# A change to a kernel

A Trainium2 kernel in raw Bass. Each change is traced through the code before it is run; then its result is given, and at the end why.

## The inputs

From the reference program:

~~~python
D_MODEL = 1024
BATCH = 1
SEQ = 256
DEPTH = 2
HEAD_DIM = 64
ROT_DIM = HEAD_DIM // 4
ROPE_THETA = 500000.0
EPS = 1e-6
Q_BLOCK = 128
A_HEADS = 4
IDX_HEADS = 8
IDX_DIM = 64
INDEX_TOPK = 256
B_HEADS = 4
MOBA_BLOCK = 256
MOBA_TOPK = 3
MOBA_Q_CHUNK = 16
C_HEADS = 4
C_VDIM = 2 * HEAD_DIM
D_FF = 2816
WIDTH_A = A_HEADS * HEAD_DIM
WIDTH_B = B_HEADS * HEAD_DIM
WIDTH_C = C_HEADS * C_VDIM
MIX_WIDTH = WIDTH_A + WIDTH_B + WIDTH_C
IN_SPLITS = (A_HEADS * HEAD_DIM, HEAD_DIM, HEAD_DIM, IDX_HEADS * IDX_DIM, IDX_DIM, IDX_HEADS,
             B_HEADS * HEAD_DIM, B_HEADS * HEAD_DIM, B_HEADS * HEAD_DIM,
             C_HEADS * 2 * HEAD_DIM, C_HEADS * 2 * HEAD_DIM, C_HEADS * C_VDIM,
             D_MODEL, D_MODEL, D_MODEL)
IN_WIDTH = sum(IN_SPLITS)
SSD_EXPAND = 2
SSD_D_INNER = SSD_EXPAND * D_MODEL
SSD_HEAD_DIM = 64
SSD_HEADS = SSD_D_INNER // SSD_HEAD_DIM
SSD_GROUPS = 4
SSD_HPG = SSD_HEADS // SSD_GROUPS
SSD_STATE = 128
SSD_CONV = 4
SSD_CHUNK = 128
def setup_inputs(seed=0):
    out = dict(first_inputs(seed))
    for name, value in second_inputs(seed + 1).items():
        if name != "x":
            out[name + "_2"] = value
    return out
def setup_inputs(seed=0):
    import zlib
    import numpy as np
    out = dict(_drawn_inputs(seed))
    spreads = {}
    factors = {'diff_subln_g': 3.215,
     'ln_ffn1_2': 5.673,
     'ln_mix_2': 3.231,
     'conv_b_2': 4.037,
     'ssd_norm_2': 19.364,
     'q_lora_norm_2': 8.0,
     'kv_lora_norm_2': 8.0,
     'q_norm_2': 8.0,
     'k_norm_2': 8.0,
     'ln_ffn2_2': 6.806,
     'd_skip_2': 8.0}
    for name, (base, spread) in spreads.items():
        noise = np.random.default_rng([zlib.crc32(name.encode()), seed]).standard_normal(out[name].shape)
        drawn = base * np.exp(spread * noise) if base else spread * noise
        out[name] = __import__('jax').numpy.asarray(drawn.astype(out[name].dtype))
    for name, factor in factors.items():
        out[name] = (out[name] * factor).astype(out[name].dtype)
    return out
~~~

## The kernel

This version passes the check below. Parts that the changes do not touch are left out, as marked.

~~~python
import math
import numpy as np
import concourse.bass as bass
from concourse import mybir
from contextlib import ExitStack
F32 = mybir.dt.float32
I32 = mybir.dt.int32
ALU = mybir.AluOpType
ACT = mybir.ActivationFunctionType
AX = mybir.AxisListType
P = 128
SEQ, D, DEPTH, FF = 256, 1024, 2, 2816
TT = SEQ // P
KD = D // P
KF = FF // P
# ... lines 16 to 18 left out
RAW, SPLIT, CHUNK = 3, 3, 2048
R32 = mybir.dt.float32r
HD = 64
# ... lines 22 to 36 left out
C_ID, C_TRI, C_MASK, C_KEEP, C_FREQ, C_END = 0, 128, 256, 384, 512, 552
# ... lines 38 to 51 left out
def build_program(nc, t, out):
    ctx = ExitStack()
    with ctx:
        def sb(name, shape, dt=F32):
            return ctx.enter_context(nc.sbuf_tensor(name, shape, dt))
        sems = []
        def sem(name):
            s = ctx.enter_context(nc.semaphore(name))
            sems.append(s)
            return s
        x = sb("x", [P, TT, D])
        h_hi = sb("h_hi", [P, KD, SEQ], R32)
        h_lo = sb("h_lo", [P, KD, SEQ], R32)
# ... lines 65 to 71 left out
        rows = sb("rows", [P, 2, P])
        cols = sb("cols", [P, 2, P])
        vecs = sb("vecs", [P, 800])
        junk = sb("junk", [P, D])
        stat = sb("stat", [P, 256])
# ... lines 77 to 80 left out
        psum = ctx.enter_context(nc.psum_tensor("banks", [P, 8, 512], F32))
# ... lines 82 to 84 left out
        ident, tri = const[:, C_ID:C_TRI], const[:, C_TRI:C_MASK]
# ... lines 86 to 89 left out
        landed = [sem(f"landed{i}") for i in range(RAW)]
        hi_made = sem("hi_made")
        lo_made = {"V": sem("lo_by_vector"), "G": sem("lo_by_gpsimd")}
        chunk_read = sem("chunk_read")
        filled = [sem(f"filled{i}") for i in range(8)]
        bank_read = [sem(f"bank_read{i}") for i in range(8)]
        params = sem("params")
        first_gains = sem("first_gains")
        v_step = sem("v_step")
        squares = sem("squares")
        rstd_made = sem("rstd_made")
        scores_made = sem("scores_made")
        probs_made = sem("probs_made")
        mixed_made = sem("mixed_made")
        io = sem("io")
        laid = sem("laid")
        rope_args = sem("rope_args")
        rope_sines = sem("rope_sines")
        gates_done = sem("gates_done")
        params2 = sem("params2")
        conv_sums = sem("conv_sums")
        convolved = sem("convolved")
        x_weighed = sem("x_weighed")
        segments = sem("segments")
        decays = sem("decays")
        maps_made = sem("maps_made")
# ... lines 116 to 121 stand in the diff
        assert numbers == list(range(numbers[0], numbers[0] + len(numbers)))
        def clear_all():
            nc.sync.sem_clear(range(numbers[0], numbers[-1] + 1))
            nc.all_engine_barrier()
        class Chain:
            def __init__(self, eng, s):
                self.eng, self.s, self.n = eng, s, 0
            def link(self, ins):
                self.n += 1
                ins.then_inc(self.s, 1)
                self.eng.wait_ge(self.s, self.n)
            def link_read(self, ins, read):
                ins.then_inc(read[0], 1)
                self.eng.wait_ge(*read)
        class Banks:
            def __init__(self, makers):
                self.n, self.at, self.next = [0] * 8, {}, {"g": 0, "a": 0}
                self.makers = makers
# ... lines 140 to 145 stand in the diff
                    bank = self.next[pool] + (0 if pool == "g" else 4)
                    self.next[pool] = (self.next[pool] + 1) % 4
                if self.n[bank]:
                    pe.wait_ge(bank_read[bank], self.n[bank])
                self.n[bank] += 1
                assert name not in self.at, name
                self.at[name] = bank, self.n[bank], len(self.through)
                return psum[:, bank, :], filled[bank]
            def was_read(self, eng, name):
                eng.wait_ge(bank_read[self.at[name][0]], self.at[name][1])
            def was_filled(self, eng, name):
                eng.wait_ge(filled[self.at[name][0]], self.at[name][1])
        def group(w, l, kt, c0, n):
            kc = CHUNK // n if kt * n > CHUNK else kt
            kc = {5: 4, 10: 8}.get(kc, kc)
            rows_ = w[l].rearrange("o (k p) n -> p (o k) n", p=P)
            return [(rows_[:, k:k + kc, c0:c0 + n], kc, n) for k in range(0, kt, kc)]
        def stream(sp, banks, chunks, vectors):
            for c, (src, kc, n) in enumerate(chunks):
                if 0 <= c - 5 < len(vectors):
                    to, small, done = vectors[c - 5]
                    sp.dma_start(to, small).then_inc(done, 16)
                if c >= RAW:
                    sp.wait_ge(*banks.lo[c - RAW])
                sp.dma_start(raw[:, c % RAW, 0:kc * n].rearrange("p (k n) -> p k n", n=n),
                             src).then_inc(landed[c % RAW], 16)
        def second_parts(eng, banks, chunks, c):
            _, kc, n = chunks[c]
            eng.wait_ge(hi_made, c + 1)
            eng.tensor_tensor(w_lo[:, c % SPLIT, 0:kc * n], raw[:, c % RAW, 0:kc * n],
                              w_hi[:, c % SPLIT, 0:kc * n].bitcast(F32), ALU.subtract).then_inc(banks.lo[c][0], 1)
# ... lines 177 to 180 left out
        class Split:
# ... lines 182 to 184 left out
            def upto(self, last):
                while self.c <= min(last, len(self.chunks) - 1):
                    c = self.c
                    _, kc, n = self.chunks[c]
                    if self.first:
                        self.eng.wait_ge(landed[c % RAW], 16 * (c // RAW + 1))
                        if c >= SPLIT:
                            self.eng.wait_ge(*self.banks.through[c - SPLIT])
                        self.eng.activation(w_hi[:, c % SPLIT, 0:kc * n], raw[:, c % RAW, 0:kc * n],
                                            ACT.Copy).then_inc(hi_made, 1)
# ... lines 195 to 197 left out
            def read(self, name):
                bank, n, c = self.banks.at[name]
                self.upto(c + self.ahead)
                self.eng.wait_ge(filled[bank], n)
                return psum[:, bank, :], (bank_read[bank], n)
# ... lines 203 to 207 left out
            def was_read(self, name):
                self.before(name)
                self.banks.was_read(self.eng, name)
        def take(pe, banks, chunks):
            c = banks.chunks
            banks.chunks += 1
            _, kc, n = chunks[c]
            pe.wait_ge(*banks.lo[c])
            view = lambda w: w[:, c % SPLIT, 0:kc * n].rearrange("p (k n) -> p k n", n=n)
            return view(w_hi), view(w_lo), kc, n
        def mul(pe, ps, lhs, rhs, first, last):
            (ah, al), (bh, bl) = lhs, rhs
            pe.matmul(ps, al, bh, start=first, stop=False)
            pe.matmul(ps, ah, bl, start=False, stop=False)
            return pe.matmul(ps, ah, bh, start=False, stop=last)
        def chunk_done(banks, mm, name):
            if name:
                bank, n, c = banks.at[name]
                mm.then_inc(filled[bank], 1)
                banks.through.append((filled[bank], n))
                banks.at[name] = bank, n, len(banks.through)
            else:
# ... lines 230 to 236 stand in the diff
                if k0 == 0:
                    ps = [banks.begin(pe, f"{name}.{i}")[0] for i in range(TT)]
                for i in range(TT):
                    for k in range(kc):
                        if ready and i == 0:
                            ready(k0 + k)
                        tok = slice(i * P, (i + 1) * P)
                        mm = mul(pe, ps[i][:, 0:n], (lhs[0][:, k0 + k, tok], lhs[1][:, k0 + k, tok]),
                                 (wh[:, k, :], wl[:, k, :]), k0 + k == 0, k0 + k == kt - 1)
                    if i < TT - 1 and k0 + kc == kt:
# ... lines 247 to 252 stand in the diff
                chunk_done(banks, mm, f"{name}.{TT - 1}" if k0 == kt else None)
                yield
# ... lines 255 to 281 stand in the diff
            for a, tile in enumerate(tiles):
                for i in range(TT):
                    n = tile(i).shape[1]
                    mm = pe.transpose(ps[0:n, a * SEQ + i * P:a * SEQ + (i + 1) * P], tile(i), ident)
            mm.then_inc(done, 1)
        def split_turned(sp_, v, name, hi, lo, k, gain=None):
            ps, read = sp_.read(name)
            dve = sp_.eng
            if gain is None:
                o = lambda d: d[:, k:k + 2, :].rearrange("p a b -> p (a b)")
                v.link(dve.tensor_copy(o(hi), ps))
                dve.tensor_tensor(o(lo), ps, o(hi).bitcast(F32), ALU.subtract).then_inc(read[0], 1)
            else:
                for a in range(2):
                    v.link(dve.tensor_scalar(hi[:, k + a, :], ps[:, a * SEQ:(a + 1) * SEQ], gain(k + a), None, ALU.mult))
                for a in range(2):
# ... lines 298 to 317 stand in the diff
            v.link(dve.tensor_scalar(hv, ss, scale, EPS, ALU.mult, ALU.add))
            v.link(dve.tensor_scalar(out_.bitcast(I32), hv.bitcast(I32), -0.5, 1597463007.0, ALU.mult, ALU.add))
            v.link(dve.tensor_scalar(hv, hv, -0.5, None, ALU.mult))
            for _ in range(3):
                v.link(dve.tensor_tensor(y2, out_, out_, ALU.mult))
                v.link(dve.tensor_tensor(y2, y2, hv, ALU.mult))
# ... lines 324 to 342 stand in the diff
                    banks.was_read(pe, f"hT{n}.{k // 2}")
            return ready
        FG = [(c0, min(512, FF - c0)) for c0 in range(0, FF, 512)]
        act_hi = place("act_hi", 0, KF, SEQ, dt=R32)
        act_lo = place("act_lo", KF * SEQ, KF, SEQ, dt=R32)
        sg = place("sg", 2 * KF * SEQ, 2, TT, 512)
        act_tok = place("act_tok", 2 * KF * SEQ + 2048, 2, TT, 512)
        def ffn_chunks(gate, up, down, l, first):
            (g, gc), (u, uc) = gate, up
            found = []
            for c0, n in FG:
                found += group(g, l, KD, gc + c0, n) + group(u, l, KD, uc + c0, n)
            if first:
# ... lines 356 to 363 stand in the diff
                    if q == 0:
                        for i in range(TT):
                            banks.was_read(pe, f"up{f}.{j}.{i}")
# ... lines 367 to 373 stand in the diff
            late = len(FG) - 1
            def ready(k):
                if k % 2 == 0 and k < 4 * late:
# ... lines 377 to 383 stand in the diff
        def ffn_act(spa, banks, f, n):
            act = spa.eng
            spa.before(f"hT{n}.3")
            act.wait_ge(rstd_made, n + 1)
            for j, (c0, width) in enumerate(FG):
                for i in range(TT):
                    ps, read = spa.read(f"gate{f}.{j}.{i}")
                    if j >= 2:
                        spa.was_read(f"up{f}.{j - 2}.{i}")
                    act.activation(sg[:, j % 2, i, 0:width], ps[:, 0:width], ACT.Silu,
                                   scale=rstd[:, i:i + 1]).then_inc(read[0], 1)
# ... lines 395 to 421 left out
        def scores_pe(pe, banks, s, step):
            for u, pairs in enumerate(step.maps):
                ps, done = banks.begin(pe, f"sc{s}.{u}", bank=4 + u)
                for m, (q, k) in enumerate(pairs):
                    mm = pe.matmul(ps[:, 0:step.keys], q[:, step.i * P:(step.i + 1) * P],
                                   k[:, 0:step.keys], start=m == 0, stop=m == len(pairs) - 1)
                mm.then_inc(done, 1)
        def turn_pe(pe, banks, s, step):
# ... lines 430 to 433 left out
            ps, done = banks.begin(pe, f"tp{s}", bank=6)
            for u in range(len(step.values)):
                for j in range(step.i + 1):
                    mm = pe.transpose(ps[:, u * SEQ + j * P:u * SEQ + (j + 1) * P],
                                      bufs.p[:, s % 2, u, j * P:(j + 1) * P], ident)
            mm.then_inc(done, 1)
        def values_pe(pe, banks, s, step):
            banks.was_read(pe, f"tp{s}")
            ps, done = banks.begin(pe, f"pv{s}", bank=7)
            for u, value in enumerate(step.values):
                for j in range(step.i + 1):
                    rhs = value(j)
                    n = rhs.shape[1]
                    mm = pe.matmul(ps[:, u * n:(u + 1) * n], bufs.pT[:, s % 2, u, j * P:(j + 1) * P], rhs,
                                   start=j == 0, stop=j == step.i)
            mm.then_inc(done, 1)
        def scores_dve(spv, v, banks, s, step):
            dve = spv.eng
            to = bufs.p[:, s % 2, :, 0:step.keys]
            for u in range(2):
# ... lines 454 to 456 left out
                dve.scalar_tensor_tensor(to[:, u, :], ps[:, 0:step.keys], step.scale, step.bias,
                                         ALU.mult, ALU.add).then_inc(read[0], 1)
            for u in range(2):
                banks.was_read(dve, f"sc{s}.{u}")
            dve.tensor_reduce(soft[:, s, 0:2], to, AX.X, ALU.max, negate=True).then_inc(scores_made, 1)
        def probs_act(spa, s, step):
# ... lines 463 to 465 left out
            for u in range(2):
                to = bufs.p[:, s % 2, u, 0:step.keys]
                ins = act.activation(to, to, ACT.Exp, bias=soft[:, s, u:u + 1], accum_out=soft[:, s, 2 + u:3 + u])
            ins.then_inc(probs_made, 1)
        def mixed_dve(spv, v, s, step):
# ... lines 471 to 473 left out
            if step.combined:
# ... lines 475 to 477 left out
                dve.scalar_tensor_tensor(a, b, soft[:, s, 6:7], a, ALU.mult, ALU.add).then_inc(mixed_made, 1)
        def turned_act(spa, banks, s, step):
# ... lines 480 to 483 left out
            spa.eng.activation(bufs.pT[:, s % 2, 0:n, 0:step.keys],
                               ps.rearrange("p (u k) -> p u k", u=2)[:, 0:n, 0:step.keys], ACT.Copy).then_inc(read[0], 1)
        def values_dve(spv, banks, s, step):
            ps, read = spv.read(f"pv{s}")
            for u, to in enumerate(step.to):
                n = to.shape[1]
                ins = spv.eng.tensor_scalar(to, ps[:, u * n:(u + 1) * n], soft[:, s, 4 + u:5 + u], None, ALU.mult)
            ins.then_inc(read[0], 1)
# ... lines 492 to 502 left out
        def rotate(v, x1, x2, to1, to2, nh, half, f0, tmp):
# ... lines 504 to 506 left out
            for n, (a, b) in enumerate(((x1, c), (x2, s), (x2, c), (x1, s))):
                ins = dve.tensor_tensor(tmp[n], a, b, ALU.mult)
                v.n += 1
                ins.then_inc(v_step, 1)
# ... lines 511 to 513 left out
        def copied(eng, to, ps, i, read):
            return eng.activation(to, ps, ACT.Copy, scale=rstd[:, i:i + 1]).then_inc(read[0], 1)
# ... lines 516 to 577 left out
        QK = ([columns(QA), columns(QA + P), lambda i: twice[:, 0, i, :], lambda i: twice[:, 1, i, :]]
              + [columns(QI + P * j) for j in range(4)] + [columns(QB + P * j) for j in range(4)]
              + [columns(QC + P * j) for j in range(8)])
# ... lines 581 to 589 stand in the diff
            for j in range(3):
                main(j)
            for j in range(4):
                turn_qk(j, 1)
            main(3)
            for j in range(4):
                banks.was_read(pe, f"tr{j}")
            for i in range(TT):
                for p in range(4):
                    for u in range(2):
                        ps, done = banks.begin(pe, f"ix{i}{p}{u}", bank=4 + 2 * (p % 2) + u)
                        pe.matmul(ps[:, 0:(i + 1) * P], qk(4 + p, HD * u)[:, i * P:(i + 1) * P],
                                  qk(3, HD * u)[:, 0:(i + 1) * P], start=True, stop=True).then_inc(done, 1)
# ... lines 603 to 630 left out
            def ready(first):
                def wait(k):
                    if k % 2 == 0:
                        banks.was_read(pe, f"oT{(first + k) // 2}")
                return wait
            o = lambda k: (o_hi[:, k:k + 4, :], o_lo[:, k:k + 4, :])
            finish(deep(pe, banks, chunks, "ya", o(0), 2, 0, ready(0)))
            finish(deep(pe, banks, chunks, "yb", o(2), 2, 4, ready(2)))
            pe.wait_ge(laid, 4)
            for j in (2, 3):
                turn_o(j, j - 2)
            finish(deep(pe, banks, chunks, "yc", o(4), 4, 0, ready(4)))
            pe.wait_ge(merged_made, 1)
# ... lines 644 to 650 stand in the diff
                c0, n = MG[j]
                for i in range(TT):
                    ps, read = spa.read(f"pj{j}.{i}")
                    copied(act, proj[:, i, c0:c0 + n], ps[:, 0:n], i, read)
            def turned(js):
                for j in js:
                    ps, read = spa.read(f"tr{j}")
                    act.activation(qkT[:, 2 * j:2 * j + 2, :].rearrange("p a b -> p (a b)"), ps, ACT.Copy).then_inc(read[0], 1)
            def gate(j):
# ... lines 660 to 666 left out
            act.activation(stat[:, 10:12], stat[:, 10:12], ACT.Exp).then_inc(act_vec, 1)
# ... lines 668 to 842 left out
        m2_hi = place("m2_hi", 14528, KD, SEQ, dt=R32)
        m2_lo = place("m2_lo", 16576, KD, SEQ, dt=R32)
# ... lines 845 to 857 left out
        XB = (4, 5, 0, 1, 2, 3)
# ... lines 859 to 881 left out
        def rows2(l):
            found = []
            for m, r0, name in ((0, 8, "ln_mix_2"), (0, 16, "ln_ffn2_2"), (0, 24, "conv_w_2"),
# ... lines 885 to 887 left out
                found.append((rows[r0:r0 + src.shape[0], m, :], src, params))
# ... lines 889 to 897 left out
                                      [o2[:, i, P * (2 * p + u):P * (2 * p + u + 1)] for u in range(2)],
                                      SQ2, causal(i)))
            return found
# ... lines 901 to 908 stand in the diff
                        for i in range(TT):
                            banks.was_read(pe, f"xb{p}.{i}")
                    turn(pe, banks, f"xbT{p}.{q}", [lambda i, k=k: xbc_tok[:, p % 2, i, k * P:(k + 1) * P]
                                                    for k in (2 * q, 2 * q + 1)])
            def turn_x(g):
                pe.wait_ge(convolved, g + 3)
                for j in range(TT):
                    ps, done = banks.begin(pe, f"xs{g}{j}", "a")
                    for k in range(4):
                        mm = pe.transpose(ps[:, k * P:(k + 1) * P], xbcT[:, 4 * g + k, j * P:(j + 1) * P], ident)
                    mm.then_inc(done, 1)
            for p in range(6):
# ... lines 921 to 923 left out
                if p == 2:
                    pe.wait_ge(laid, 1)
                    ps, done = banks.begin(pe, "acum", "a")
                    for j in range(TT):
                        pe.matmul(ps[:, 32 * j:32 * j + 32], tri, dta[:, j, :], start=True, stop=True)
                    pe.matmul(ps[:, 64:96], ones[:, :], dta[:, 0, :], start=True, stop=True).then_inc(done, 1)
                if p == 4:
                    pe.wait_ge(convolved, 2)
                    for j in range(TT):
                        ps, done = banks.begin(pe, f"cb{j}", "a")
                        for g in range(GROUPS):
                            tok = slice(j * P, (j + 1) * P)
                            mm = pe.matmul(ps[:, g * P:(g + 1) * P], xbcT[:, 16 + g, tok], xbcT[:, 20 + g, tok],
                                           start=True, stop=True)
                        mm.then_inc(done, 1)
                    ps, done = banks.begin(pe, "Bt", "a")
                    for g in range(GROUPS):
                        mm = pe.transpose(ps[:, g * P:(g + 1) * P], xbcT[:, 16 + g, 0:P], ident)
                    mm.then_inc(done, 1)
# ... lines 943 to 947 left out
            def state_of(g):
# ... lines 949 to 951 left out
                ps, done = banks.begin(pe, f"st{g}", "a")
                pe.matmul(ps, B_tok[:, g * P:(g + 1) * P], x_state[:, g % 2, :], start=True, stop=True).then_inc(done, 1)
            def off_of(g):
                banks.was_read(pe, f"st{g}")
                ps, done = banks.begin(pe, f"of{g}", "a")
                pe.matmul(ps, xbcT[:, 20 + g, P:SEQ], state[:, g % 2, :], start=True, stop=True).then_inc(done, 1)
# ... lines 958 to 976 left out
            for s in range(n + 2):
                if s < n:
                    g, j, hh = SCAN[s]
                    ps, done = banks.begin(pe, f"R{s}", bank=4 + s % 2)
                    for q in range(4):
                        head = 8 * g + 4 * hh + q
                        mm = pe.matmul(ps[:, q * P:(q + 1) * P], dta[:, j, head:head + 1].broadcast_to([P, P]), tri,
                                       start=True, stop=True)
                    mm.then_inc(done, 1)
# ... lines 986 to 990 left out
                if s >= 2:
                    g, j, hh = SCAN[s - 2]
                    pe.wait_ge(maps_made, s - 1)
                    ps, done = banks.begin(pe, f"dg{s - 2}", bank=6 + s % 2)
                    for q in range(4):
                        c0 = HD * (8 * g + 4 * hh + q)
                        mm = pe.matmul(ps[:, q * HD:(q + 1) * HD], maps_of(s - 2)[:, q, :], xdt[:, j, c0:c0 + HD],
                                       start=True, stop=True)
                    mm.then_inc(done, 1)
# ... lines 1000 to 1010 left out
            finish(deep(pe, banks, chunks, "so", (y_hi, y_lo), KI2,
                        ready=lambda k: banks.was_read(pe, f"yT{k // 2}")))
# ... lines 1013 to 1024 left out
            for s in range(STEPS2 + 2):
                if s < STEPS2:
                    scores_pe(pe, banks, s, steps[s])
                    if s % 2 == 0:
                        next(gate_steps[s // 2])
                    else:
                        finish(gate_steps[s // 2])
# ... lines 1032 to 1035 left out
            for s in (STEPS2 - 2, STEPS2 - 1):
                banks.was_read(pe, f"pv{s}")
            for j in range(4):
                turn(pe, banks, f"oT{j}", [lambda i, k=k: o2[:, i, k * P:(k + 1) * P] for k in (2 * j, 2 * j + 1)])
            finish(deep(pe, banks, chunks, "ym", (o2_hi, o2_lo), KD, ready=lambda k: banks.was_read(pe, f"oT{k // 2}")))
# ... lines 1041 to 1047 stand in the diff
                spa.before(f"xbT{j}.1")
                act.wait_ge(conv_sums, j + 1)
                to = xbcT[:, 4 * XB[j]:4 * XB[j] + 4, :].rearrange("p a b -> p (a b)")
                act.activation(to, to, ACT.Silu).then_inc(convolved, 1)
# ... lines 1052 to 1056 left out
            narrow("m0", 0, 512)
            act.wait_ge(vec_act, 1)
            act.activation(decay[:, 0, 0, 0:64], decay[:, 0, 0, 0:64], ACT.Exp, scale=-1.0)
            act.activation(ALOG, ALOG, ACT.Exp).then_inc(act_vec, 1)
            for p in range(6):
# ... lines 1062 to 1071 left out
                if p == 4:
                    ps, read = spa.read("Bt")
                    act.activation(B_tok[:, :], ps, ACT.Copy).then_inc(read[0], 1)
# ... lines 1075 to 1077 left out
            for g in range(GROUPS):
# ... lines 1079 to 1081 left out
                act.activation(state[:, g % 2, :], ps, ACT.Copy).then_inc(read[0], 1)
# ... lines 1083 to 1093 left out
            for j in range(3):
# ... lines 1095 to 1097 left out
                act.activation(q2[:, 0, 512 * j:512 * j + 512], ps, ACT.Copy, scale=rstd_q[:, 0:1]).then_inc(read[0], 1)
            spa.before("uq2.1")
            act.wait_ge(gated, 4)
            for i in range(TT):
                for half in range(2):
                    act.wait_ge(squares, 4 + 2 * i + half)
                    act.activation(junk[:, :], y[:, i, D * half:D * half + D], ACT.Square,
                                   accum_out=stat[:, 144 + 2 * i + half:145 + 2 * i + half]).then_inc(squares, 1)
            for j in range(4):
                ps, read = spa.read(f"kv{j}.0")
                act.activation(kv2[:, 0, 512 * j:512 * j + 512], ps, ACT.Copy, scale=rstd_kv[:, 0:1]).then_inc(read[0], 1)
            for m, to in enumerate((qT2, kT2)):
                for p in range(6):
                    ps, read = spa.read(f"qk{m}{p}")
                    act.activation(to[:, 2 * p:2 * p + 2, :].rearrange("p a b -> p (a b)"), ps, ACT.Copy).then_inc(read[0], 1)
# ... lines 1113 to 1128 left out
        def z_silu(spa, banks, z):
            for i in range(TT):
# ... lines 1131 to 1133 left out
                spa.eng.activation(xdt[:, i, 512 * z:512 * z + 512], ps, ACT.Silu, scale=rstd[:, i:i + 1]).then_inc(read[0], 1)
        def mix2_dve(spv, v, banks):
# ... lines 1136 to 1272 left out
            dve.wait_ge(squares, 8)
# ... lines 1274 to 1343 left out
        with nc.Block() as block:
# ... lines 1345 to 1352 left out
            def _(act):
                act.wait_ge(rope_args, 1)
                act.activation(rope[:, 1, :, :].rearrange("p a b -> p (a b)"), ang, ACT.Sin).then_inc(rope_sines, 1)
                act.activation(sn, ang, ACT.Sin, scale=0.5).then_inc(rope_sines, 1)
            @block.vector
            def _(dve):
# ... lines 1359 to 1369 left out
                v.link(dve.tensor_scalar(turns, ang, 1.0 / (2 * math.pi), 12582912.0, ALU.mult, ALU.add))
                v.link(dve.tensor_scalar(turns, turns, 12582912.0, None, ALU.subtract))
# ... lines 1372 to 1374 left out
                for c in (c1, c2, c3):
                    v.link(dve.scalar_tensor_tensor(ang, turns, -c, ang, ALU.mult, ALU.add))
                dve.tensor_scalar(ang, ang, 3.1415925, -3.1415925, ALU.min, ALU.max).then_inc(rope_args, 1)
                dve.wait_ge(rope_sines, 2)
# ... lines 1379 to 1384 stand in the diff
            return ["GV"[c > 1 and c % 2 == 0] for c in range(len(chunks))]
        def mixer_makers(chunks):
            return ["G"] * len(chunks)
        with nc.Fori(0, DEPTH) as layer:
            l = bass.ds(layer, 1)
            ffn_w = [[(t["ffn_w_gate"][:, f], 0), (t["ffn_w_up"][:, f], 0), t["ffn_w_down"][:, f]] for f in range(2)]
            ffns, mixer = [ffn_chunks(*w, l, f == 0) for f, w in enumerate(ffn_w)], mix1_chunks(l)
            chunks = ffns[0] + mixer + ffns[1]
            banks = Banks(ffn_makers(ffns[0]) + mixer_makers(mixer) + ffn_makers(ffns[1]))
            with nc.Block() as block:
                @block.tensor
                def _(pe):
                    norm_pe(pe, banks, 0)
# ... lines 1398 to 1408 stand in the diff
                    sp.dma_start(rows[0:24, 0, :],
                                 t["norm_g"][l].rearrange("o n (k p) -> (o n k) p", p=P)).then_inc(first_gains, 16)
# ... lines 1411 to 1413 left out
                    gpsimd_parts(pool, banks, chunks)
                @block.scalar
# ... lines 1416 to 1426 stand in the diff
                def _(dve):
                    v = Chain(dve, v_step)
                    spv = Split(dve, banks, chunks, False)
                    ps, read = spv.read("gains")
                    v.link_read(dve.tensor_copy(cols[:, 0, 0:24], ps[:, 0:24]), read)
                    norm_dve(spv, v, banks, 0, gain(0))
                    ffn_dve(spv, v, banks, 0)
                    norm_dve(spv, v, banks, 1, gain(1), "down0", 0.5)
# ... lines 1435 to 1441 stand in the diff
        with nc.Fori(0, DEPTH) as layer:
            l = bass.ds(layer, 1)
            ffn1_w = ((t["ffn1_w13_2"], 0), (t["ffn1_w13_2"], FF), t["ffn1_w2_2"])
            ffn2_w = ((t["ffn2_w13_2"], 0), (t["ffn2_w13_2"], FF), t["ffn2_w2_2"])
            ffns, mixer = [ffn_chunks(*w, l, f == 0) for f, w in enumerate((ffn1_w, ffn2_w))], mix2_chunks(l)
            chunks = ffns[0] + mixer + ffns[1]
            banks = Banks(ffn_makers(ffns[0]) + mixer_makers(mixer) + ffn_makers(ffns[1]))
            with nc.Block() as block:
                @block.tensor
                def _(pe):
                    norm_pe(pe, banks, 0)
# ... lines 1453 to 1467 stand in the diff
                    sp.dma_start(rows[0:KD, 0, :],
                                 t["ln_ffn1_2"][l].rearrange("o (k p) -> (o k) p", p=P)).then_inc(first_gains, 16)
# ... lines 1470 to 1472 left out
                    gpsimd_parts(pool, banks, chunks)
                @block.scalar
# ... lines 1475 to 1485 stand in the diff
                def _(dve):
                    v = Chain(dve, v_step)
                    spv = Split(dve, banks, chunks, False)
                    ps, read = spv.read("gains")
                    v.link_read(dve.tensor_copy(cols[:, 0, 0:KD], ps[:, 0:KD]), read)
                    norm_dve(spv, v, banks, 0, gain(0))
                    ffn_dve(spv, v, banks, 0)
                    for m, n in enumerate((120, 46)):
                        ps, read = spv.read(f"gains{m}")
                        v.link_read(dve.tensor_copy(cols[:, m, 0:n], ps[:, 0:n]), read)
                    norm_dve(spv, v, banks, 1, gain(1), "down0", 0.5)
# ... lines 1497 to 1503 stand in the diff
            @block.sync
            def _(sp):
# ... lines 1506 to 1521 left out
~~~

## The check

Each version is built for the chip and then run in the instruction-level simulator with its race detector on. The run must end, and the outputs must be finite and agree with the reference within bounds. A version can fail by a data race, a semaphore race, a deadlock, NaN or inf, wrong values, a read of memory that it has not written, or a refusal by the build. The simulator fills memory that was never written with NaN and refuses most reads of bytes that still belong to an earlier tile. The race detector takes semaphore waits and drains, with what follows from them, as order. Queue order serves between TensorE's matmuls and transposes, except in the row-tile case below; on another engine it does not order a compute instruction's write after an earlier compute instruction's read, whatever the distance. It also counts as data races, when nothing orders them, two engines on one PSUM bank and 32-partition quadrant, reads included; two matmuls from different row tiles of one tiling mode into one bank and quadrant; and two Pool instructions in which different Q7 cores both read or both write the same 16 partitions, the cores being counted from each operand's start partition. A wait on an engine's compute instruction covers its earlier compute instructions. Most reads of SBUF or PSUM bytes last written under another tensor's name are refused, padding included.

## Change 1, to the kernel above

~~~diff
--- before.py
+++ after.py
@@ -116,6 +116,7 @@
         gated = sem("gated")
         top_used = sem("top_used")
         merged_made = sem("merged_made")
+        turned_high = sem("turned_high")
         act_vec = sem("act_vec")
         vec_act = sem("vec_act")
         numbers = [s.num for s in sems]
@@ -140,6 +141,7 @@
                 self.lo = [(lo_made[m], makers[:c + 1].count(m)) for c, m in enumerate(makers)]
                 self.chunks = 0
                 self.partly = 0
+                self.highs, self.high_at = 0, {}
                 self.through = []
             def begin(self, pe, name, pool="g", bank=None):
                 if bank is None:
@@ -230,7 +232,7 @@
                 mm.then_inc(chunk_read, 1)
                 banks.partly += 1
                 banks.through.append((chunk_read, banks.partly))
-        def product(pe, banks, chunks, name, lhs, kt, ready=None, halves=False):
+        def product(pe, banks, chunks, name, lhs, kt, ready=None, halves=False, between=None):
             k0 = 0
             while k0 < kt:
                 wh, wl, kc, n = take(pe, banks, chunks)
@@ -247,6 +249,8 @@
                         bank = banks.at[f"{name}.{i}"]
                         banks.at[f"{name}.{i}"] = bank[0], bank[1], len(banks.through)
                         mm.then_inc(filled[bank[0]], 1)
+                    if between and k0 == i == 0:
+                        between()
                     if halves and i < TT - 1:
                         yield
                 k0 += kc
@@ -255,27 +259,39 @@
         def finish(steps):
             for _ in steps:
                 pass
-        def deep(pe, banks, chunks, name, lhs, kt, bank0=0, ready=None):
+        def deep(pe, banks, chunks, name, lhs, kt, bank0=0, ready=None, between=None):
+            def part(chunk, k0, half):
+                wh, wl = chunk
+                for i in range(TT):
+                    for k in range(2):
+                        if ready and half == 0 and i == 0:
+                            ready(k0 + k)
+                        tok, to = slice(i * P, (i + 1) * P), slice(half * 512, half * 512 + 512)
+                        mm = mul(pe, psum[:, bank0 + 2 * half + i, :],
+                                 (lhs[0][:, k0 + k, tok], lhs[1][:, k0 + k, tok]),
+                                 (wh[:, k, to], wl[:, k, to]), k0 + k == 0, k0 + k == kt - 1)
+                    if k0 + 2 == kt and (half, i) != (1, TT - 1):
+                        at = banks.at[f"{name}.{i}{half}"]
+                        banks.at[f"{name}.{i}{half}"] = at[0], at[1], len(banks.through)
+                        mm.then_inc(filled[at[0]], 1)
+                return mm
             for k0 in range(0, kt, 2):
-                wh, wl, kc, n = take(pe, banks, chunks)
+                if k0 + 2 == kt and between:
+                    break
+                chunk = take(pe, banks, chunks)[0:2]
                 if k0 == 0:
-                    for i in range(TT):
-                        for half in range(2):
-                            banks.begin(pe, f"{name}.{i}{half}", bank=bank0 + 2 * i + half)
-                for half in range(2):
-                    for i in range(TT):
-                        for k in range(2):
-                            if ready and half == 0 and i == 0:
-                                ready(k0 + k)
-                            tok, to = slice(i * P, (i + 1) * P), slice(half * 512, half * 512 + 512)
-                            mm = mul(pe, psum[:, bank0 + 2 * i + half, :],
-                                     (lhs[0][:, k0 + k, tok], lhs[1][:, k0 + k, tok]),
-                                     (wh[:, k, to], wl[:, k, to]), k0 + k == 0, k0 + k == kt - 1)
-                        if k0 + 2 == kt and (half, i) != (1, TT - 1):
-                            at = banks.at[f"{name}.{i}{half}"]
-                            banks.at[f"{name}.{i}{half}"] = at[0], at[1], len(banks.through)
-                            mm.then_inc(filled[at[0]], 1)
-                chunk_done(banks, mm, f"{name}.{TT - 1}1" if k0 + 2 == kt else None)
+                    for half in range(2):
+                        for i in range(TT):
+                            banks.begin(pe, f"{name}.{i}{half}", bank=bank0 + 2 * half + i)
+                part(chunk, k0, 0)
+                if k0 + 4 == kt and between:
+                    late = take(pe, banks, chunks)[0:2]
+                    part(late, k0 + 2, 0)
+                    chunk_done(banks, part(chunk, k0, 1), None)
+                    between()
+                    chunk_done(banks, part(late, k0 + 2, 1), f"{name}.{TT - 1}1")
+                else:
+                    chunk_done(banks, part(chunk, k0, 1), f"{name}.{TT - 1}1" if k0 + 2 == kt else None)
                 yield
         def turn(pe, banks, name, tiles, pool="a", bank=None):
             ps, done = banks.begin(pe, name, pool, bank)
@@ -298,20 +314,38 @@
                     ins = dve.scalar_tensor_tensor(lo[:, k + a, :], ps[:, a * SEQ:(a + 1) * SEQ], gain(k + a),
                                                    hi[:, k + a, :].bitcast(F32), ALU.mult, ALU.subtract)
                 ins.then_inc(read[0], 1)
-        def norm_pe(pe, banks, n, update=None):
-            for j in range(4):
+        def norm_pe(pe, banks, n, update=None, js=range(4)):
+            for j in js:
                 if update and j % 2 == 0:
                     for i in range(TT):
                         banks.was_read(pe, f"{update}.{i}{j // 2}")
                 turn(pe, banks, f"hT{n}.{j}", [lambda i, k=k: x[:, i, k * P:(k + 1) * P] for k in (2 * j, 2 * j + 1)])
-        def norm_act(spa, banks, n, update=None, more=0):
+        def high_turned(spa, name, hi, k, gain):
+            ps, read = spa.read(name)
+            for a in range(2):
+                ins = spa.eng.activation(hi[:, k + a, :], ps[:, a * SEQ:(a + 1) * SEQ], ACT.Copy, scale=gain(k + a))
+            ins.then_inc(turned_high, 1)
+            spa.banks.highs += 1
+            spa.banks.high_at[name] = spa.banks.highs
+        def low_turned(spv, name, hi, lo, k, gain):
+            ps, read = spv.read(name)
+            spv.eng.wait_ge(turned_high, spv.banks.high_at[name])
+            for a in range(2):
+                ins = spv.eng.scalar_tensor_tensor(lo[:, k + a, :], ps[:, a * SEQ:(a + 1) * SEQ], gain(k + a),
+                                                   hi[:, k + a, :].bitcast(F32), ALU.mult, ALU.subtract)
+            ins.then_inc(read[0], 1)
+        def norm_act(spa, banks, n, gain, update=None, more=0):
+            def square(i):
+                if i or n:
+                    spa.eng.wait_ge(squares, 2 * n + more + i)
+                spa.eng.activation(junk[:, :], x[:, i, :], ACT.Square, accum_out=stat[:, i:i + 1]).then_inc(squares, 1)
+            for j in range(4):
+                high_turned(spa, f"hT{n}.{j}", h_hi, 2 * j, gain)
             for i in range(TT):
                 if update:
                     for half in range(2):
                         spa.was_read(f"{update}.{i}{half}")
-                if i or n:
-                    spa.eng.wait_ge(squares, 2 * n + more + i)
-                spa.eng.activation(junk[:, :], x[:, i, :], ACT.Square, accum_out=stat[:, i:i + 1]).then_inc(squares, 1)
+                square(i)
         def rsqrt(v, ss, scale, out_, work):
             dve = v.eng
             y2, hv = work
@@ -324,19 +358,19 @@
                 v.link(dve.scalar_tensor_tensor(out_, y2, 1.5, out_, ALU.add, ALU.mult))
         rstd = stat[:, 2:4]
         def norm_dve(spv, v, banks, n, gain, update=None, factor=1.0, more=0):
-            if update:
-                residual(spv, update, factor)
-            for j in range(4):
-                split_turned(spv, v, f"hT{n}.{j}", h_hi, h_lo, 2 * j, gain)
+            for half in range(2):
+                if update:
+                    residual(spv, update, factor, half)
+                for j in (2 * half, 2 * half + 1):
+                    low_turned(spv, f"hT{n}.{j}", h_hi, h_lo, 2 * j, gain)
             spv.eng.wait_ge(squares, 2 * (n + 1) + more)
             rsqrt(v, stat[:, 0:2], 1.0 / D, rstd, (stat[:, 4:6], stat[:, 6:8]))
             spv.eng.sem_inc(rstd_made, 1)
-        def residual(spv, name, factor):
-            for half in range(2):
-                for i in range(TT):
-                    ps, read = spv.read(f"{name}.{i}{half}")
-                    to = x[:, i, half * 512:half * 512 + 512]
-                    spv.eng.scalar_tensor_tensor(to, ps, factor, to, ALU.mult, ALU.add).then_inc(read[0], 1)
+        def residual(spv, name, factor, half):
+            for i in range(TT):
+                ps, read = spv.read(f"{name}.{i}{half}")
+                to = x[:, i, half * 512:half * 512 + 512]
+                spv.eng.scalar_tensor_tensor(to, ps, factor, to, ALU.mult, ALU.add).then_inc(read[0], 1)
         def h_ready(pe, banks, n):
             def ready(k):
                 if k % 2 == 0:
@@ -356,8 +390,9 @@
                 (src, kc, n), half = found[0], found[0][1] // 2
                 found[0:1] = [(src[:, 0:half, :], half, n), (src[:, half:kc, :], kc - half, n)]
             return found + group(down, l, KF, 0, D)
-        def ffn_pe(pe, banks, chunks, f, n):
+        def ffn_pe(pe, banks, chunks, f, n, update=None, after=None):
             h = (h_hi, h_lo)
+            banks.next["g"] = 0
             def turn_acts(j):
                 c0, width = FG[j]
                 for q in range(width // 256):
@@ -367,7 +402,8 @@
                     turn(pe, banks, f"actT{f}.{j}.{q}",
                          [lambda i, k=k: act_tok[:, j % 2, i, k * P:(k + 1) * P] for k in (2 * q, 2 * q + 1)])
             for j in range(len(FG)):
-                finish(product(pe, banks, chunks, f"gate{f}.{j}", h, KD, h_ready(pe, banks, n) if j == 0 else None))
+                finish(product(pe, banks, chunks, f"gate{f}.{j}", h, KD, h_ready(pe, banks, n) if j == 0 else None,
+                               between=(lambda: norm_pe(pe, banks, n, update, (2, 3))) if update and j == 0 else None))
                 finish(product(pe, banks, chunks, f"up{f}.{j}", h, KD))
                 if j:
                     turn_acts(j - 1)
@@ -377,7 +413,7 @@
                     banks.was_read(pe, f"actT{f}.{k // 4}.{k % 4 // 2}")
                 elif k % 2 == 0:
                     banks.was_read(pe, f"actT{f}.{late}.0")
-            down = deep(pe, banks, chunks, f"down{f}", (act_hi, act_lo), KF, ready=ready)
+            down = deep(pe, banks, chunks, f"down{f}", (act_hi, act_lo), KF, ready=ready, between=after)
             next(down)
             turn_acts(late)
             finish(down)
@@ -581,9 +617,11 @@
         STEPS1 = 16
         def mix1_pe(pe, banks, chunks):
             h = (h_hi, h_lo)
+            banks.next["g"] = 0
             gate_steps = [product(pe, banks, chunks, f"gg{j}", h, KD, halves=j >= 2) for j in range(6)]
             def main(j):
-                finish(product(pe, banks, chunks, f"pj{j}", h, KD, h_ready(pe, banks, 1) if j == 0 else None))
+                finish(product(pe, banks, chunks, f"pj{j}", h, KD, h_ready(pe, banks, 1) if j == 0 else None,
+                               between=(lambda: norm_pe(pe, banks, 1, "down0", (2, 3))) if j == 0 else None))
             def turn_qk(j, n):
                 pe.wait_ge(laid, n)
                 turn(pe, banks, f"tr{j}", QK[2 * j:2 * j + 2])
@@ -644,7 +682,8 @@
             for j in range(4):
                 turn(pe, banks, f"mT{j}", [lambda i, k=k: merged[:, i, k * P:(k + 1) * P] for k in (2 * j, 2 * j + 1)])
             finish(deep(pe, banks, chunks, "wo", (m_hi, m_lo), KD,
-                        ready=lambda k: banks.was_read(pe, f"mT{k // 2}")))
+                        ready=lambda k: banks.was_read(pe, f"mT{k // 2}"),
+                        between=lambda: norm_pe(pe, banks, 2, "wo", (0, 1))))
         def mix1_act(spa, banks):
             act = spa.eng
             def main(j):
@@ -901,8 +940,10 @@
         SCAN = [(g, j, hh) for g in range(GROUPS) for j in range(TT) for hh in range(2)]
         def mix2_pe(pe, banks, chunks):
             h = (h_hi, h_lo)
+            banks.next["g"] = 0
             ready = h_ready(pe, banks, 1)
-            finish(product(pe, banks, chunks, "m0", h, KD, ready))
+            finish(product(pe, banks, chunks, "m0", h, KD, ready,
+                           between=lambda: norm_pe(pe, banks, 1, "down0", (2, 3))))
             def turn_xbc(p):
                 for q in range(2):
                     if q == 0:
@@ -1041,7 +1082,8 @@
             pe.wait_ge(merged_made, 1)
             for j in range(4):
                 turn(pe, banks, f"mT{j}", [lambda i, k=k: ys[:, i, k * P:(k + 1) * P] for k in (2 * j, 2 * j + 1)])
-            finish(deep(pe, banks, chunks, "wo", (m2_hi, m2_lo), KD, ready=lambda k: banks.was_read(pe, f"mT{k // 2}")))
+            finish(deep(pe, banks, chunks, "wo", (m2_hi, m2_lo), KD, ready=lambda k: banks.was_read(pe, f"mT{k // 2}"),
+                        between=lambda: norm_pe(pe, banks, 2, "wo", (0, 1))))
         def mix2_act(spa, banks):
             act = spa.eng
             def silu(j):
@@ -1379,6 +1421,8 @@
                 v.link(dve.tensor_tensor(sn, sn, sn, ALU.mult))
                 v.link(dve.tensor_scalar(rope[:, 0, :, :].rearrange("p a b -> p (a b)"), sn, -2.0, 1.0, ALU.mult, ALU.add))
         clear_all()
+        def gains_made(act, banks, name):
+            banks.was_read(act, name)
         def gain(n):
             return lambda k: cols[:, 0, n * KD + k:n * KD + k + 1]
         def ffn_makers(chunks):
@@ -1398,11 +1442,9 @@
                     pe.wait_ge(first_gains, 16)
                     ps, done = banks.begin(pe, "gains", "g")
                     pe.transpose(ps[:, 0:24], rows[0:24, 0, :], ident[0:24, 0:24]).then_inc(done, 1)
-                    ffn_pe(pe, banks, chunks, 0, 0)
-                    norm_pe(pe, banks, 1, "down0")
+                    ffn_pe(pe, banks, chunks, 0, 0, after=lambda: norm_pe(pe, banks, 1, "down0", (0, 1)))
                     mix1_pe(pe, banks, chunks)
-                    norm_pe(pe, banks, 2, "wo")
-                    ffn_pe(pe, banks, chunks, 1, 2)
+                    ffn_pe(pe, banks, chunks, 1, 2, "wo")
                     assert banks.chunks == len(chunks)
                 @block.sync
                 def _(sp):
@@ -1416,11 +1458,12 @@
                 def _(act):
                     spa = Split(act, banks, chunks, True)
                     spa.upto(1)
-                    norm_act(spa, banks, 0)
+                    gains_made(act, banks, "gains")
+                    norm_act(spa, banks, 0, gain(0))
                     ffn_act(spa, banks, 0, 0)
-                    norm_act(spa, banks, 1, "down0")
+                    norm_act(spa, banks, 1, gain(1), "down0")
                     mix1_act(spa, banks)
-                    norm_act(spa, banks, 2, "wo")
+                    norm_act(spa, banks, 2, gain(2), "wo")
                     ffn_act(spa, banks, 1, 2)
                     spa.upto(len(chunks))
                 @block.vector
@@ -1435,7 +1478,8 @@
                     mix1_dve(spv, v, banks)
                     norm_dve(spv, v, banks, 2, gain(2), "wo", 1.0)
                     ffn_dve(spv, v, banks, 1)
-                    residual(spv, "down1", 0.5)
+                    for half in range(2):
+                        residual(spv, "down1", 0.5, half)
                     spv.upto(len(chunks))
             clear_all()
         bufs.p, bufs.pT = probs2, probsT2
@@ -1453,15 +1497,15 @@
                     pe.wait_ge(first_gains, 16)
                     ps, done = banks.begin(pe, "gains", "g")
                     pe.transpose(ps[:, 0:KD], rows[0:KD, 0, :], ident[0:KD, 0:KD]).then_inc(done, 1)
-                    ffn_pe(pe, banks, chunks, 0, 0)
-                    pe.wait_ge(params, 16 * 7)
-                    for m, n in enumerate((120, 46)):
-                        ps, done = banks.begin(pe, f"gains{m}", bank=4 + m)
-                        pe.transpose(ps[:, 0:n], rows[0:n, m, :], ident[0:n, 0:n]).then_inc(done, 1)
-                    norm_pe(pe, banks, 1, "down0")
+                    def early():
+                        pe.wait_ge(params, 16 * 7)
+                        for m, n in enumerate((120, 46)):
+                            ps, done = banks.begin(pe, f"gains{m}", bank=4 + m)
+                            pe.transpose(ps[:, 0:n], rows[0:n, m, :], ident[0:n, 0:n]).then_inc(done, 1)
+                        norm_pe(pe, banks, 1, "down0", (0, 1))
+                    ffn_pe(pe, banks, chunks, 0, 0, after=early)
                     mix2_pe(pe, banks, chunks)
-                    norm_pe(pe, banks, 2, "wo")
-                    ffn_pe(pe, banks, chunks, 1, 2)
+                    ffn_pe(pe, banks, chunks, 1, 2, "wo")
                     assert banks.chunks == len(chunks)
                 @block.sync
                 def _(sp):
@@ -1475,11 +1519,13 @@
                 def _(act):
                     spa = Split(act, banks, chunks, True)
                     spa.upto(1)
-                    norm_act(spa, banks, 0)
+                    gains_made(act, banks, "gains")
+                    norm_act(spa, banks, 0, gain(0))
                     ffn_act(spa, banks, 0, 0)
-                    norm_act(spa, banks, 1, "down0")
+                    gains_made(act, banks, "gains0")
+                    norm_act(spa, banks, 1, gain(1), "down0")
                     mix2_act(spa, banks)
-                    norm_act(spa, banks, 2, "wo", 4)
+                    norm_act(spa, banks, 2, gain(2), "wo", 4)
                     ffn_act(spa, banks, 1, 2)
                     spa.upto(len(chunks))
                 @block.vector
@@ -1497,7 +1543,8 @@
                     mix2_dve(spv, v, banks)
                     norm_dve(spv, v, banks, 2, gain(2), "wo", 1.0, 4)
                     ffn_dve(spv, v, banks, 1)
-                    residual(spv, "down1", 0.5)
+                    for half in range(2):
+                        residual(spv, "down1", 0.5, half)
                     spv.upto(len(chunks))
             clear_all()
         with nc.Block() as block:
~~~

### Trace

1. Hunks in order.
- Semaphore `turned_high` is added; `Banks` gains `highs` and `high_at`.
- `product` gets `between`, called after token tile 0 of the first chunk.
- `deep` moves banks to `bank0 + 2 * half + i`. With `between` it holds two chunks, finishes half 0, calls `between`, then finishes half 1.
- `norm_pe` takes `js`. ACT writes `h_hi` (`high_turned`) and DVE writes `h_lo` (`low_turned`).
- `norm_act` turns before it squares, and `residual` goes per half.
- `ffn_pe`, `mix1_pe` and `mix2_pe` reset `next["g"]` and pass `between`.
- `gains_made` is new; ACT calls it for "gains", and for "gains0" in the second loop.
- The second loop's parameter transposes move into `early`.

2. Semaphore numbers. `turned_high` is created between `merged_made` and `act_vec`, so it enters `sems` before the consecutive-number assert and lies in the cleared range. `Banks` is built anew per layer body, so `highs` starts at 0 after each `clear_all`. The scalar block stands before the vector block, so `high_at` is filled before `low_turned` looks it up.

3. Does `h_hi` race? `high_turned` waits for the bank's `filled`, which covers all earlier PE reads of the old `h_hi`. `low_turned` waits for `turned_high` before it reads PSUM and `h_hi`, so ACT and DVE do not meet on the bank. PE waits for the `bank_read` that DVE raises, and ACT's write stands behind that. The PSUM page warns of two engines on one bank and quadrant; the `turned_high` wait keeps them apart.

4. Operands: ACT reads fp32 PSUM with a `[P,1]` fp32 scale and writes R32 in SBUF. The Trainium skill's ScalarE page allows a per-partition pointer scale, and `copied` has the same form. The write into R32 matches the `w_hi` activation. Legal.

5. `deep` for down0, kt = 22. Trips k0 = 0 to 16 take one chunk each. At k0 = 18, chunk c is taken, half 0 runs into banks 0 and 1, then the late chunk c+1 is taken and its half 0 runs with k = 20, 21. `filled[0]` and `filled[1]` rise, half 1 of chunk c follows and is closed, `between` runs, then the late half 1 closes banks 2 and 3. At k0 = 20 the loop breaks. For wo, kt = 8, the pair is k0 = 4 and 6. With three split slots, chunk c+1 overwrites c-2, which is already through. No slot cycle here.

6. Is the chunk index recorded for half 0 too low? `len(banks.through)` is c there, though c+1 is needed. Chunk counts for ffn 0: gate 0 has 3 after the split, up 0 has 2, the four other 512 columns have 4 each (5 to 20), then gate 5 is chunk 21, up 5 is 22, and down is 23 to 33. DVE reading `down0.00` goes at least through chunk 32, even if its left-out `ahead` were 0. Chunk 33 is odd, so `ffn_makers` gives it to "G"; mixer chunks are all "G". DVE owes no second part, so this closes.

7. Half order. `norm_pe` with j = 0 waits for `down0.00` and `down0.10`; x columns 0 to 511 are what k = 0 to 3 transposes. DVE's half 1 residual writes columns 512 to 1023, disjoint. With j = 2 it waits for half 1. The next `product` begins in banks 0 and 1, already read. For a 512-wide first column kc is 4, so `ready(4)` comes after `between` has created hT.2. The width of pj0 is left out.

8. First-loop `gains_made(act, banks, "gains")`: ACT has done `spa.upto(1)`. PE's "gains" transpose needs only `first_gains` and the hT0 turns, with no weight chunk. DVE copies and raises `bank_read[0]`. The wait is met, and `cols` is ordered before ACT's scale reads.

9. Second-loop call: `gains_made(act, banks, "gains0")`, after `ffn_act(spa, banks, 0, 0)`. Its body is `banks.was_read(act, name)`, which only does `eng.wait_ge(bank_read[4], ...)`. Contrast `Split.was_read`, which first calls `self.before(name)`. Does ACT still owe first parts at this moment? ACT is the `first` Split: it alone writes `w_hi` and raises `hi_made`, and only inside `upto`.

10. How far is ACT then? Its last visible reads in `ffn_act` are `gate0.5.0` and `gate0.5.1`, chunk 21. It cannot have gone far past that: `upto` for chunk c waits for `through[c - 3]`. PE runs `next(down)` (chunk 23) and then `turn_acts(5)`, which needs act_tok from ACT's silu of gate 5. So `through[24]` cannot precede that silu, and at most chunks up to 26 have first parts, whatever `ahead` is. Lines 395 to 421 are left out; a later read there of an actT turn would carry an index of at most 24 plus `ahead`.

11. What does "gains0" need? It is begun in `early`, called as `between` in down0 after `part(late, k0 + 2, 0)`. That is after `take` of chunk 33, which does `pe.wait_ge(*banks.lo[33])`; chunk 33's low part waits for `hi_made >= 34`. Only ACT raises it. ACT stands in its wait for `bank_read[4]`, which DVE raises after PE fills "gains0". PE stops in down0 at the first chunk without a first part. The cycle is ACT to DVE to PE to the low parts to ACT.

12. Could another call have driven the chunks? Before the change `norm_act(spa, banks, 1, "down0")` reached `spa.was_read("down0.00")`, whose `before` presumably led to `upto`. Now `high_turned`'s `spa.read("hT1.0")` would do so with index 33, but it stands after the blocking wait. In the first loop no such call comes between, so that loop proceeds. Nor can an earlier increment meet the wait: the recorded count for bank 4 includes the "gains0" use, so earlier readings stay one short.

13. Weighing. The PSUM, `h_hi` and bank changes hold on the printed lines. The second loop's ACT wait on "gains0" comes before ACT has made the remaining down0 first parts, on every schedule. The one reservation is an unseen line at the end of `ffn_act` that might run the splits through chunk 33. The forecast is that the first loop finishes and the second stalls in down0 of its first layer.

Verdict before the run: it deadlocks (chance of passing: 9 in 100).

### Result

The version deadlocked.

~~~text
DeadlockException: Deadlock detected!
simulate(): machine quiescent with 22 timeline(s) still parked — deadlock:
  core 0 I-10684: parked on SemWait { wait: SyncWait { sync_type: semaphore, id: 103, ant_name: Some("hi_made"), wait_mode: sem_ge_imm, wait_value: Some(26), wait_reg: None }, receive_overhead_ns: 35 }
  core 0 I-10962: parked on SemWait { wait: SyncWait { sync_type: semaphore, id: 119, ant_name: Some("bank_read4"), wait_mode: sem_ge_imm, wait_value: Some(5), wait_reg: None }, receive_overhead_ns: 4 }
  core 0 I-11711: parked on SemWait { wait: SyncWait { sync_type: semaphore, id: 103, ant_name: Some("hi_made"), wait_mode: sem_ge_imm, wait_value: Some(27), wait_reg: None }, receive_overhead_ns: 7 }
[cut]
~~~

## Trying a fix

Step 11 found this cycle. `bank_read4` at 5 is ACT's wait for "gains0", after hT0.0 and three `actT0` turns. `hi_made` at 26 and 27 are the low parts of chunks 25 (GpSimd) and 26 (vector). ACT must first make first parts through chunk 33.

~~~diff
--- before.py
+++ after.py
@@ -1523,5 +1523,5 @@
                     norm_act(spa, banks, 0, gain(0))
                     ffn_act(spa, banks, 0, 0)
-                    gains_made(act, banks, "gains0")
+                    spa.was_read("gains0")
                     norm_act(spa, banks, 1, gain(1), "down0")
                     mix2_act(spa, banks)
~~~

"gains0" records index 33, the index `down0.00` had when the old `norm_act` passed through `Split.was_read`, so `before` should reach chunk 33. Chunks to 35 need only `through[32]`, closed before `early`. "gains" needs no chunk and stays. The risks are the left-out `before` and `ahead`, and a race or deadlock later in the second loop that the stall hid; the bank and `cols` orders look sound. Chance of passing: 84 in 100.

The patched version passed the check.

The run bears out the cycle and the guess that the left-out `before` reaches chunk 33; it was not run on a chip. The patch cures the fault: ACT makes the owed first parts, then waits for the same count. It gives up nothing of the change, since `high_turned` reads "hT1.0" next at the same index. The two "gains" calls keep the bare wait. It holds because that bank is filled before any weight chunk and, as the passing run shows, because DVE's read of "gains" first needs no first part beyond the two that `spa.upto(1)` made.

## Why change 1 failed

The rule is general: a `wait_ge` must not depend on an increment that the waiter's own later instructions bring about. Before the change ACT's first call after `ffn_act` was `spa.was_read` on "down0.00", whose index was then 33, as that of "gains0" is now, so the owed first parts came before the wait. The Trainium skill's page on debugging hangs lists unsatisfiable waits as a cause, so a chip would hang too (not run).

The trace in hindsight. The forecast was right. Steps 9 to 11 decided it, and they hold on recounting: down0 is chunks 23 to 33, "gains0" carries index 33, and the bound of chunk 26 in step 10 stands. The result settles the reservation of steps 10 and 13: no unseen line of `ffn_act` ran the splits through chunk 33, for `hi_made` >= 26 was never met. Step 12's reading that `before` leads to `upto` rested on left-out lines; the patched version, which passed with that one call exchanged, supports it. Step 8 left the value of `ahead` out of DVE's read of "gains"; a wait on `bank_read4` >= 5 while `hi_made` >= 26 is unmet places the stall in the second loop, past that point (in the first loop the fifth use of bank 4 is hT1.1, begun only after PE took chunk 33).

To carry over. When a wait is added to an engine that also produces work for others in a hand-written order, check whether the awaited event depends on work that engine has yet to issue. Here a wait on a bank filled inside a weight product had to come after the pending splits, and `Split.was_read` issues those before it waits.
